# Moving the odd layer's gate-row sums into the preceding FFN's down projection, with the finished gate row parked in DRAM, plus retimed side work

A Trainium2 kernel in Tile, reviewed for correctness before it was run.

## The reference

~~~python
import math
import jax
import jax.numpy as jnp
from jax import lax
import numpy as np
D_MODEL = 1024
BATCH = 1
SEQ = 512
DEPTH = 2
CHUNK = 64
QBLK = 128
POOL_WINDOWS = (2, 4, 8, 16)
POOL_GROUP = D_MODEL // 8
POOL_WIDTH = POOL_GROUP * len(POOL_WINDOWS)
DSA_HEADS = 8
DSA_HEAD_DIM = D_MODEL // 16
DSA_WIDTH = DSA_HEADS * DSA_HEAD_DIM
KV_RANK = D_MODEL // 8
IDX_HEADS = 4
IDX_DIM = D_MODEL // 16
TOPK_MAX = 256
MIX_WIDTH = POOL_WIDTH + DSA_WIDTH
EVEN_SPLITS = (POOL_WIDTH,
               POOL_WIDTH + DSA_WIDTH,
               POOL_WIDTH + DSA_WIDTH + KV_RANK,
               POOL_WIDTH + DSA_WIDTH + KV_RANK + IDX_HEADS * IDX_DIM,
               POOL_WIDTH + DSA_WIDTH + KV_RANK + IDX_HEADS * IDX_DIM + IDX_DIM)
EVEN_IN = EVEN_SPLITS[-1] + IDX_HEADS
GDN_HEADS = 8
GDN_HEAD_DIM = D_MODEL // GDN_HEADS
GDN_WIDTH = GDN_HEADS * GDN_HEAD_DIM
SHORT_CONV = 4
ODD_SPLITS = (3 * GDN_WIDTH, 4 * GDN_WIDTH, 4 * GDN_WIDTH + GDN_HEADS)
ODD_IN = 4 * GDN_WIDTH + 2 * GDN_HEADS
D_FF = (8 * D_MODEL // 3) // 128 * 128
FFN_CONV = 3
DEEPNORM_ALPHA = (2 * DEPTH) ** 0.25
DEEPNORM_BETA = (8 * DEPTH) ** -0.25
LN_EPS = 1e-5
RMS_EPS = 1e-6
N_EVEN = (DEPTH + 1) // 2
N_ODD = DEPTH // 2
kernel_name = 'hybrid_pool_dsa_gdn_convffn_trunk'
def layer_norm(x, g, b):
    xf = x.astype(jnp.float32)
    mu = xf.mean(-1, keepdims=True)
    var = jnp.square(xf - mu).mean(-1, keepdims=True)
    return ((xf - mu) * lax.rsqrt(var + LN_EPS) * g + b).astype(x.dtype)
def rms_norm(x, g):
    xf = x.astype(jnp.float32)
    return (xf * lax.rsqrt(jnp.mean(xf * xf, -1, keepdims=True) + RMS_EPS) * g).astype(x.dtype)
def l2_norm(x):
    xf = x.astype(jnp.float32)
    return xf * lax.rsqrt(jnp.sum(xf * xf, -1, keepdims=True) + RMS_EPS)
def causal_dwconv(x, w):
    k = w.shape[0]
    return lax.conv_general_dilated(
        x, w[:, None, :], window_strides=(1,), padding=[(k - 1, 0)],
        dimension_numbers=('NWC', 'WIO', 'NWC'), feature_group_count=x.shape[-1])
def adaln_post_norm(x, c, mod_w, mod_b, ln_g, ln_b, sublayer):
    mod = jax.nn.silu(c) @ mod_w + mod_b
    shift, scale, gate = jnp.split(mod[:, None, :], 3, axis=-1)
    y = sublayer(x * (1.0 + scale) + shift)
    return layer_norm(DEEPNORM_ALPHA * x + gate * y, ln_g, ln_b)
def pool_mixer(u, w_pool, scale):
    b, s, _ = u.shape
    ug = u.reshape(b, s, len(POOL_WINDOWS), POOL_GROUP)
    cs = jnp.pad(jnp.cumsum(ug.astype(jnp.float32), axis=1), ((0, 0), (1, 0), (0, 0), (0, 0)))
    t = jnp.arange(1, s + 1)
    means = []
    for gi, win in enumerate(POOL_WINDOWS):
        lo = jnp.maximum(t - win, 0)
        cnt = (t - lo).astype(jnp.float32)
        means.append((cs[:, 1:, gi] - cs[:, lo, gi]) / cnt[None, :, None])
    pooled = jnp.stack(means, axis=2).astype(u.dtype) - ug
    y = jnp.einsum('bsgc,gcd->bsgd', pooled, w_pool)
    return y.reshape(b, s, POOL_WIDTH) * scale
def dsa_attention(q, ckv, q_idx, k_idx, w_idx, w_uk, w_uv):
    b, s, h, dh = q.shape
    topk = min(TOPK_MAX, s // 4)
    nblk = s // QBLK
    q_lat = jnp.einsum('bshd,hrd->bshr', q, w_uk)
    w_idx = w_idx * (IDX_HEADS ** -0.5 * IDX_DIM ** -0.5)
    key_chunk = jnp.arange(s) // CHUNK
    def blocks(t):
        return jnp.moveaxis(t.reshape((b, nblk, QBLK) + t.shape[2:]), 1, 0)
    def attend(args):
        ql, qi, wi, pos = args
        qchunk = pos // CHUNK
        rel = jax.nn.relu(jnp.einsum('bthd,bsd->bths', qi, k_idx).astype(jnp.float32))
        score = jnp.einsum('bths,bth->bts', rel, wi.astype(jnp.float32))
        adm = key_chunk[None, :] <= qchunk[:, None]
        score = jnp.where(adm[None], score, -jnp.inf)
        _, sel = lax.top_k(score, topk)
        kv_sel = jax.vmap(lambda cb, ib: cb[ib])(ckv, sel)
        valid = (sel // CHUNK) <= qchunk[None, :, None]
        logits = jnp.einsum('bthr,btkr->bthk', ql, kv_sel).astype(jnp.float32) * dh ** -0.5
        logits = jnp.where(valid[:, :, None, :], logits, -jnp.inf)
        p = jax.nn.softmax(logits, axis=-1).astype(kv_sel.dtype)
        return jnp.einsum('bthk,btkr->bthr', p, kv_sel)
    qpos = jnp.arange(s).reshape(nblk, QBLK)
    o = lax.map(attend, (blocks(q_lat), blocks(q_idx), blocks(w_idx), qpos))
    o = jnp.moveaxis(o, 0, 1).reshape(b, s, h, KV_RANK)
    return jnp.einsum('bshr,hrd->bshd', o, w_uv)
def pool_dsa_mixer(h, w_in, pool_w, pool_scale, kv_norm, w_uk, w_uv, w_out):
    b, s, _ = h.shape
    proj = h @ w_in
    u, q, ckv, qi, ki, wi = jnp.split(proj, EVEN_SPLITS, axis=-1)
    y_pool = pool_mixer(u, pool_w, pool_scale)
    y_dsa = dsa_attention(q.reshape(b, s, DSA_HEADS, DSA_HEAD_DIM), rms_norm(ckv, kv_norm),
                          qi.reshape(b, s, IDX_HEADS, IDX_DIM), ki, wi, w_uk, w_uv)
    y = jnp.concatenate([y_pool, y_dsa.reshape(b, s, DSA_WIDTH)], axis=-1)
    return y @ w_out
def gated_delta_rule(q, k, v, beta, g):
    b, s, h, dk = q.shape
    dv = v.shape[-1]
    n = s // CHUNK
    def to_chunks(t):
        t = t.astype(jnp.float32).reshape((b, n, CHUNK, h) + t.shape[3:])
        return jnp.moveaxis(t, 3, 1)
    q, k, v, beta, g = [to_chunks(t) for t in (q, k, v, beta, g)]
    q = q * dk ** -0.5
    gc = jnp.cumsum(g, axis=-1)
    ar = jnp.arange(CHUNK)
    strict = ar[:, None] > ar[None, :]
    incl = ar[:, None] >= ar[None, :]
    diff = gc[..., :, None] - gc[..., None, :]
    dec_strict = jnp.where(strict, jnp.exp(jnp.where(strict, diff, 0.0)), 0.0)
    dec_incl = jnp.where(incl, jnp.exp(jnp.where(incl, diff, 0.0)), 0.0)
    kb = k * beta[..., None]
    a = jnp.einsum('bhncd,bhnsd->bhncs', kb, k) * dec_strict
    eye = jnp.eye(CHUNK, dtype=jnp.float32)
    t_mat = lax.linalg.triangular_solve(a + eye, jnp.broadcast_to(eye, a.shape),
                                        left_side=True, lower=True, unit_diagonal=True)
    u = t_mat @ (v * beta[..., None])
    w = t_mat @ (kb * jnp.exp(gc)[..., None])
    attn = jnp.einsum('bhncd,bhnsd->bhncs', q, k) * dec_incl
    q_dec = q * jnp.exp(gc)[..., None]
    k_dec = k * jnp.exp(gc[..., -1:] - gc)[..., None]
    chunk_decay = jnp.exp(gc[..., -1])
    xs = tuple(jnp.moveaxis(t, 2, 0) for t in (q_dec, k_dec, u, w, attn, chunk_decay))
    def step(state, inp):
        qd, kd, uc, wc, at, cd = inp
        v_new = uc - wc @ state
        o = qd @ state + at @ v_new
        state = state * cd[..., None, None] + jnp.swapaxes(kd, -1, -2) @ v_new
        return state, o
    s0 = jnp.zeros((b, h, dk, dv), jnp.float32)
    _, o = lax.scan(step, s0, xs)
    return jnp.transpose(o, (1, 0, 3, 2, 4)).reshape(b, s, h, dv)
def gdn_mixer(h, w_in, conv_w, a_log, dt_bias, out_norm, w_out):
    b, s, _ = h.shape
    proj = h @ w_in
    qkv, gate, beta_raw, a_raw = jnp.split(proj, ODD_SPLITS, axis=-1)
    qkv = jax.nn.silu(causal_dwconv(qkv, conv_w))
    q, k, v = [t.reshape(b, s, GDN_HEADS, GDN_HEAD_DIM) for t in jnp.split(qkv, 3, axis=-1)]
    beta = jax.nn.sigmoid(beta_raw.astype(jnp.float32))
    g = -jnp.exp(a_log.astype(jnp.float32)) * jax.nn.softplus(a_raw.astype(jnp.float32) + dt_bias)
    o = gated_delta_rule(l2_norm(q), l2_norm(k), v, beta, g)
    o = rms_norm(o, out_norm) * jax.nn.silu(gate.reshape(b, s, GDN_HEADS, GDN_HEAD_DIM).astype(jnp.float32))
    return o.reshape(b, s, GDN_WIDTH).astype(h.dtype) @ w_out
def conv_ffn(h, w_up, conv_w, conv_b, w_down):
    up = causal_dwconv(h @ w_up, conv_w) + conv_b
    a, v = jnp.split(up, 2, axis=-1)
    return (jax.nn.silu(a) * v) @ w_down
def setup_inputs(seed: int = 0) -> dict:
    key = jax.random.key(seed)
    keys = iter(jax.random.split(key, 64))
    def nrm(shape, std):
        return std * jax.random.normal(next(keys), shape, jnp.float32)
    d = D_MODEL
    ne, no, nl = N_EVEN, N_ODD, DEPTH
    mod_std = 0.5 * d ** -0.5
    x = nrm((BATCH, SEQ, d), 1.0)
    c = nrm((BATCH, d), 1.0)
    e_mod_w = nrm((ne, d, 3 * d), mod_std)
    e_mod_b = nrm((ne, 3 * d), 0.01)
    e_w_in = nrm((ne, d, EVEN_IN), d ** -0.5)
    e_pool_w = nrm((ne, len(POOL_WINDOWS), POOL_GROUP, POOL_GROUP), POOL_GROUP ** -0.5)
    e_pool_scale = 1.0 + nrm((ne, POOL_WIDTH), 0.1)
    e_kv_norm = 1.0 + nrm((ne, KV_RANK), 0.05)
    e_w_uk = nrm((ne, DSA_HEADS, KV_RANK, DSA_HEAD_DIM), KV_RANK ** -0.5)
    e_w_uv = nrm((ne, DSA_HEADS, KV_RANK, DSA_HEAD_DIM), KV_RANK ** -0.5)
    e_w_out = nrm((ne, MIX_WIDTH, d), DEEPNORM_BETA * MIX_WIDTH ** -0.5)
    e_ln_g = 1.0 + nrm((ne, d), 0.05)
    e_ln_b = nrm((ne, d), 0.01)
    o_mod_w = nrm((no, d, 3 * d), mod_std)
    o_mod_b = nrm((no, 3 * d), 0.01)
    o_w_in = nrm((no, d, ODD_IN), d ** -0.5)
    o_conv_w = nrm((no, SHORT_CONV, 3 * GDN_WIDTH), SHORT_CONV ** -0.5)
    o_a_log = jnp.log(1.0 + 15.0 * jax.random.uniform(next(keys), (no, GDN_HEADS), jnp.float32))
    dt = jnp.exp(jax.random.uniform(next(keys), (no, GDN_HEADS), jnp.float32,
                                    math.log(1e-3), math.log(1e-1)))
    o_dt_bias = dt + jnp.log(-jnp.expm1(-dt))
    o_out_norm = 1.0 + nrm((no, GDN_HEAD_DIM), 0.05)
    o_w_out = nrm((no, GDN_WIDTH, d), DEEPNORM_BETA * GDN_WIDTH ** -0.5)
    o_ln_g = 1.0 + nrm((no, d), 0.05)
    o_ln_b = nrm((no, d), 0.01)
    f_mod_w = nrm((nl, d, 3 * d), mod_std)
    f_mod_b = nrm((nl, 3 * d), 0.01)
    f_w_up = nrm((nl, d, 2 * D_FF), d ** -0.5)
    f_conv_w = nrm((nl, FFN_CONV, 2 * D_FF), FFN_CONV ** -0.5)
    f_conv_b = nrm((nl, 2 * D_FF), 0.01)
    f_w_down = nrm((nl, D_FF, d), DEEPNORM_BETA * D_FF ** -0.5)
    f_ln_g = 1.0 + nrm((nl, d), 0.05)
    f_ln_b = nrm((nl, d), 0.01)
    return {'x': x, 'c': c,
            'e_mod_w': e_mod_w, 'e_mod_b': e_mod_b, 'e_w_in': e_w_in, 'e_pool_w': e_pool_w,
            'e_pool_scale': e_pool_scale, 'e_kv_norm': e_kv_norm, 'e_w_uk': e_w_uk, 'e_w_uv': e_w_uv,
            'e_w_out': e_w_out, 'e_ln_g': e_ln_g, 'e_ln_b': e_ln_b,
            'o_mod_w': o_mod_w, 'o_mod_b': o_mod_b, 'o_w_in': o_w_in, 'o_conv_w': o_conv_w,
            'o_a_log': o_a_log, 'o_dt_bias': o_dt_bias, 'o_out_norm': o_out_norm, 'o_w_out': o_w_out,
            'o_ln_g': o_ln_g, 'o_ln_b': o_ln_b,
            'f_mod_w': f_mod_w, 'f_mod_b': f_mod_b, 'f_w_up': f_w_up, 'f_conv_w': f_conv_w,
            'f_conv_b': f_conv_b, 'f_w_down': f_w_down, 'f_ln_g': f_ln_g, 'f_ln_b': f_ln_b}
def reference(x, c, e_mod_w, e_mod_b, e_w_in, e_pool_w, e_pool_scale, e_kv_norm, e_w_uk, e_w_uv,
              e_w_out, e_ln_g, e_ln_b, o_mod_w, o_mod_b, o_w_in, o_conv_w, o_a_log, o_dt_bias,
              o_out_norm, o_w_out, o_ln_g, o_ln_b, f_mod_w, f_mod_b, f_w_up, f_conv_w, f_conv_b,
              f_w_down, f_ln_g, f_ln_b):
    for layer in range(DEPTH):
        i = layer // 2
        if layer % 2 == 0:
            mixer = lambda h: pool_dsa_mixer(h, e_w_in[i], e_pool_w[i], e_pool_scale[i], e_kv_norm[i],
                                             e_w_uk[i], e_w_uv[i], e_w_out[i])
            x = adaln_post_norm(x, c, e_mod_w[i], e_mod_b[i], e_ln_g[i], e_ln_b[i], mixer)
        else:
            mixer = lambda h: gdn_mixer(h, o_w_in[i], o_conv_w[i], o_a_log[i], o_dt_bias[i],
                                        o_out_norm[i], o_w_out[i])
            x = adaln_post_norm(x, c, o_mod_w[i], o_mod_b[i], o_ln_g[i], o_ln_b[i], mixer)
        ffn = lambda h: conv_ffn(h, f_w_up[layer], f_conv_w[layer], f_conv_b[layer], f_w_down[layer])
        x = adaln_post_norm(x, c, f_mod_w[layer], f_mod_b[layer], f_ln_g[layer], f_ln_b[layer], ffn)
    return x
_drawn_inputs = setup_inputs
def setup_inputs(seed=0):
    import zlib
    import numpy as np
    out = dict(_drawn_inputs(seed))
    spreads = {}
    factors = {'e_mod_b': 8.0,
     'e_pool_scale': 7.636,
     'e_kv_norm': 8.0,
     'e_w_uk': 5.031,
     'e_ln_b': 5.7,
     'o_mod_b': 8.0,
     'o_a_log': 8.0,
     'o_dt_bias': 2.685,
     'o_out_norm': 8.0,
     'o_ln_b': 5.658,
     'f_mod_b': 8.0,
     'f_conv_b': 8.0,
     'f_ln_b': 3.76}
    for name, (base, spread) in spreads.items():
        noise = np.random.default_rng([zlib.crc32(name.encode()), seed]).standard_normal(out[name].shape)
        drawn = base * np.exp(spread * noise) if base else spread * noise
        out[name] = jnp.asarray(drawn.astype(out[name].dtype))
    for name, factor in factors.items():
        out[name] = (out[name] * factor).astype(out[name].dtype)
    return out
~~~

## The kernel before

This version passed the check below.

Parts that the change does not touch are left out, as marked.

~~~python
import math
from contextlib import ExitStack
import concourse.bass as bass
import concourse.tile as tile
from concourse import bass_utils, mybir
from concourse.masks import make_identity, make_lower_triangular, make_upper_triangular
from concourse._compat import with_exitstack
F32 = mybir.dt.float32
F32R = mybir.dt.float32r
AF = mybir.ActivationFunctionType
ALU = mybir.AluOpType
P = 128
S = 512
D = 1024
NB = S // P
KC = D // P
DFF = 2688
NF = DFF // P
ALPHA = 4.0 ** 0.25
LN_EPS = 1e-5
RMS_EPS = 1e-6
class Trunk:
    def __init__(self, ctx, tc, a, out, subs):
        self.tc, self.nc, self.a, self.out, self.subs = tc, tc.nc, a, out, subs
        pool = lambda name, **k: ctx.enter_context(tc.tile_pool(name=name, **k))
        self.const = pool("const", bufs=1)
        self.sm = pool("small", bufs=2)
        self.big = pool("big", bufs=1)
        self.psum = pool("psum", bufs=5, space=bass.MemoryType.PSUM)
        self.dram = pool("scratch", bufs=1, space=bass.MemoryType.DRAM)
        self.uid = 0
        self.started = None
        self.hold = None
        self.gens = []
        self.parts = {}
        self.turns = {}
        self.made = None
    def nm(self, s):
        self.uid += 1
        return f"{s}_{self.uid}"
    def after(self, inst, prev):
        self.tc.add_manual_dep(inst.ins, prev.ins.name, mybir.DependencyInfo(mybir.DependencyClass.NoSync, mybir.DependencyReason.DATA), reason="order")
    def behind(self, inst, prev):
        self.tc.add_manual_dep(inst.ins, prev.ins.name, mybir.DependencyInfo(mybir.DependencyClass.Sync, mybir.DependencyReason.DATA), reason="order")
    def go(self, gen, rate=1):
        item = [gen, rate]
        self.gens.append(item)
        return item
    def pump(self, n=1):
        for _ in range(n):
            for item in list(self.gens):
                for _ in range(item[1]):
                    if next(item[0], self) is self:
                        self.gens.remove(item)
                        break
    def drain(self):
        while self.gens:
            self.pump()
    BUFS = {"wr": 3, "wh": 5, "wl": 5, "h4": 8, "g4": 14, "t": 5, "c": 5, "x": 4, "xn": 2, "gate": 1, "mr": 2, "acc": 1}
    def b(self, tag, shape, dt=F32):
        return self.big.tile(shape, dt, tag=tag, name=self.nm(tag), bufs=self.BUFS[tag])
    def s(self, shape, tag, dt=F32, bufs=2):
        return self.sm.tile(shape, dt, tag=tag, name=self.nm(tag), bufs=bufs)
    def ps(self, tag="chain"):
        return self.psum.tile([P, 512], F32, tag=tag, name=self.nm(tag), bufs={"main": 4, "chain": 3, "side": 1}[tag])
    def split(self, src, shape, htag, ltag, lo_eng=None):
        nc = self.nc
        hi, lo = self.b(htag, shape, F32R), self.b(ltag, shape, F32R)
        nc.scalar.activation(hi, src, AF.Copy)
        (lo_eng or nc.vector).tensor_tensor(lo, src, hi.bitcast(F32), op=ALU.subtract)
        return hi, lo
    def mm3(self, ps, l, r, start, stop):
        mm = self.nc.tensor.matmul
        inst = mm(ps, l[0], r[0], start=start, stop=False)
        mm(ps, l[0], r[1], start=False, stop=False)
        mm(ps, l[1], r[0], start=False, stop=stop)
        return inst
    def load_w(self, src, c0, n=P, lo_eng=None, tags=("wh", "wl")):
        raw = self.b("wr", [P, KC, n])
        self.nc.sync.dma_start(raw, src[:, c0:c0 + n].rearrange("(k p) n -> p k n", p=P))
        return self.split(raw, [P, KC, n], *tags, lo_eng)
    def load_rows(self, src, r0, tags=("wh", "wl"), lo_eng=None):
        raw = self.b("wr", [P, D])
        self.nc.sync.dma_start(raw, src[r0:r0 + P, :])
        return self.split(raw, [P, D], *tags, lo_eng)
    FIRST = 5
    ORDER = [(t[0], int(t[1])) for t in ("g0 g1 g2 g3 g4 k0 k1 k2 k3 k4 k5 k6 k7 q0 q1 q2 q3 g5 "
                                         "q4 q5 q6 q7 v0 v1 v2 v3 v4 v5 v6 v7 g6 g7").split()]
    QUIET = [("q", 5), ("q", 6), ("q", 7), ("v", 0)]
    YS = [("v", 1), ("v", 3), ("v", 5), ("v", 6)]
    def tiles(self, kind):
        if kind == "f":
            return [(n * P, P) for f in range(NF) for n in (f, NF + f)]
        if kind == "o":
            col = {"g": 3 * D, "k": D, "q": 0, "v": 2 * D}
            return [(4 * D, 16)] + [(col[k] + n * P, P) for k, n in self.ORDER]
        return [(1152, P), (1280, P), (1408, 68), (1024, P)] + [(512 + j * P, P) for j in range(4)] + [(j * P, P) for j in (3, 2, 1, 0)]
    def prefetch(self, i, lo_eng=None):
        self.pre = []
        if i < len(self.subs):
            kind, l = self.subs[i]
            src = self.a[{"e": "e_w_in", "o": "o_w_in", "f": "f_w_up"}[kind]][l]
            self.pre = [self.load_w(src, *t, lo_eng) for t in self.tiles(kind)[:self.FIRST]]
    TURN = {0: 2, 2: 3}
    def proj(self, ps, w, h, cols=slice(0, S), ks=range(KC)):
        for k in ks:
            inst = self.mm3(ps[:, cols], [t[:, k, :] for t in w], [t[k // 2][:, k % 2, cols] for t in h], k == 0, k == KC - 1)
        return inst
    def projs(self, src, tiles, h, start=None, lo_eng=None):
        nc = self.nc
        first = self.FIRST if start is None else 4
        ws, pss = [], []
        if start is None:
            ws = self.pre
            pss = [self.ps("main" if n < 4 else "side") for n in range(first)]
# ... lines 116 to 120 left out
        else:
# ... lines 122 to 124 left out
            for b, nk in enumerate(self.BLOCKS):
                made += nk
                for t in tiles[len(ws):min(first, len(ws) + 2)]:
                    ws.append(self.load_w(src, *t, nc.gpsimd))
                    pss.append(self.ps("main" if len(pss) < 4 else "side"))
                todo = list(enumerate(zip(tiles, ws, pss)))
                late = b == len(self.BLOCKS) - 2
                if late:
                    next(start)
                for n, (t, w, p) in todo:
                    self.proj(p[:t[1]], w, h, ks=range(done[n], made))
                    done[n] = made
                if not late and b + 1 < len(self.BLOCKS):
                    next(start)
        AHEAD = 3 if self.kind == "o" else 2
        eng = lambda n: lo_eng[n] if isinstance(lo_eng, list) else lo_eng
        ahead = [self.load_w(src, *t, eng(first + n)) for n, t in enumerate(tiles[first:first + AHEAD])]
        for t, w, p in zip(tiles, ws, pss):
            if start is None:
                self.proj(p[:t[1]], w, h, slice(S // 2, S))
            yield p[:t[1]]
        for n in range(first, len(tiles)):
            m = tiles[n][1]
            p = self.ps("main")
            self.proj(p[:m], ahead.pop(0), h)
            if n + AHEAD < len(tiles):
                ahead.append(self.load_w(src, *tiles[n + AHEAD], eng(n + AHEAD)))
            yield p[:m]
    def load_x(self, tb, t, c):
        self.nc.sync.dma_start(t, self.a["x"][0, tb * P:(tb + 1) * P, c])
        return t
    def columns(self, parts, name):
        nc = self.nc
        st = self.s([P, P], "stage")
        inst = nc.gpsimd.memset(st, 0.0)
        if self.started is not None:
            self.after(inst, self.started)
        r = 0
        for ap, n in parts:
            nc.sync.dma_start(st[r:r + n, :], ap)
            r += n
        p = self.ps()
        nc.tensor.transpose(p[:, :P], st, self.ident)
        o = self.const.tile([P, r], F32, name=name)
        nc.vector.tensor_copy(o[:, :r], p[:, :r])
        return o
    def setup(self):
        nc, a, c = self.nc, self.a, self.const
        self.xs = [self.b("x", [P, D]) for _ in range(NB)]
        self.ident = c.tile([P, P], F32, name="ident")
        make_identity(nc, self.ident)
        self.junk = c.tile([P, P], F32, name="junk")
        nc.vector.memset(self.junk, 1.0)
        self.ones = c.tile([P, P], F32R, name="ones")
        nc.vector.tensor_copy(self.ones, self.junk)
        self.mhalf = c.tile([P, 32], F32, name="mhalf")
        nc.vector.memset(self.mhalf, -0.5)
        self.cs = self.columns([(a["c"][0].rearrange("(k p) -> k p", p=P), KC)], "cs")
        nc.scalar.activation(self.cs[:, :KC], self.cs[:, :KC], AF.Silu)
        kind, l = self.subs[0]
        self.pc0 = self.columns([(a[kind + "_mod_b"][l, 0:2 * D].rearrange("(r p) -> r p", p=P), 16)], "pc0")
        nc.vector.tensor_scalar(self.pc0[:, KC:], self.pc0[:, KC:], 1.0, None, op0=ALU.add)
    def params(self):
        a = self.a
        parts = []
        for i, (kind, l) in enumerate(self.subs):
            parts.append((a[kind + "_mod_b"][l, 0:2 * D].rearrange("(r p) -> r p", p=P), 16))
            parts.append((a[kind + "_ln_g"][l].rearrange("(r p) -> r p", p=P), 8))
            parts.append((a[kind + "_ln_b"][l].rearrange("(r p) -> r p", p=P), 8))
        self.pc = self.columns(parts, "pc")
    def mod_acc(self, i, j):
        nc = self.nc
        kind, l = self.subs[i]
        w = self.a[kind + "_mod_w"][l]
        kind = self.kind
        acc = self.b("acc", [P, D])
        for k in range(KC):
            c = self.cs[:, k:k + 1]
            n = D if kind == "f" else 512
            for q in range(D // n):
                part = acc[:, q * n:(q + 1) * n]
                raw = self.b("g4" if kind == "f" else "mr", [P, n])
                nc.sync.dma_start(raw, w[k * P:(k + 1) * P, j * D + q * n:j * D + (q + 1) * n])
                if self.mod_off_dve and (kind == "e" or q):
                    r = part if k == 0 else raw
                    inst = nc.scalar.activation(r, raw, AF.Copy, scale=c)
                    if k:
                        nc.gpsimd.tensor_tensor(part, part, r, op=ALU.add)
                    elif self.hold is not None:
                        self.after(inst, self.hold)
                elif k == 0:
                    nc.vector.tensor_scalar(part, raw, c, None, op0=ALU.mult)
                else:
                    nc.vector.scalar_tensor_tensor(part, raw, c, part, op0=ALU.mult, op1=ALU.add)
            yield
        return acc
    def mod_cols(self, i, j):
        nc = self.nc
        acc = yield from self.mod_acc(i, j)
        yield
        o = self.s([P, KC], f"modc{j}")
        for q in range(2):
            self.sum_rows(acc[:, q * 512:(q + 1) * 512], o[:, 4 * q:4 * q + 4])
            yield
        nc.vector.tensor_tensor(o, o, self.pc[:, 32 * i + 8 * j:32 * i + 8 * j + 8], op=ALU.add)
        return o
    def sum_rows(self, acc, out, tag="side"):
        n = out.shape[1]
        p = self.ps(tag)
        for k in range(n):
            self.nc.tensor.transpose(p[:, k * P:(k + 1) * P], acc[:, k * P:(k + 1) * P], self.ident)
        self.nc.vector.tensor_reduce(out, p[:, :n * P].rearrange("p (k n) -> p k n", n=P), op=ALU.add, axis=mybir.AxisListType.X)
    def mod_gb(self, i):
        nc = self.nc
        sc = yield from self.mod_cols(i, 1)
        sh = yield from self.mod_cols(i, 0)
        G = self.s([P, KC], "G")
        nc.vector.tensor_scalar(G, sc, 1.0, None, op0=ALU.add)
        B = sh
        if i > 0:
            c0 = 32 * (i - 1) + 16
            B = self.s([P, KC], "B")
            nc.vector.tensor_tensor(B, self.pc[:, c0 + 8:c0 + 16], G, op=ALU.mult)
            nc.vector.tensor_tensor(B, B, sh, op=ALU.add)
            nc.vector.tensor_tensor(G, G, self.pc[:, c0:c0 + 8], op=ALU.mult)
        self.GB = (G, B)
    def mod_gate(self, i):
        nc = self.nc
        kind, l = self.subs[i]
        acc = yield from self.mod_acc(i, 2)
        for q in range(2):
            row, part = self.b("mr", [1, 512]), acc[0:1, q * 512:(q + 1) * 512]
            nc.sync.dma_start(row, self.a[kind + "_mod_b"][l:l + 1, 2 * D + q * 512:2 * D + (q + 1) * 512])
            nc.gpsimd.tensor_tensor(part, part, row, op=ALU.add)
        g = self.b("gate", [P, D])
        for h in range(2):
            part = acc[:, h * 512:(h + 1) * 512]
            hi, lo = self.b("mr", [P, 512], F32R), self.b("mr", [P, 512], F32R)
            nc.scalar.activation(hi, part, AF.Copy)
            nc.gpsimd.tensor_tensor(lo, part, hi.bitcast(F32), op=ALU.subtract)
            yield
            p = self.ps("side")
            nc.tensor.matmul(p, self.ones, hi, start=True, stop=False)
            nc.tensor.matmul(p, self.ones, lo, start=False, stop=True)
            nc.scalar.activation(g[:, h * 512:(h + 1) * 512], p, AF.Copy)
        self.gate = g
    def side(self, i):
        yield from self.affine(i)
        yield from self.mod_gate(i)
        if i == 0:
            self.params()
        if i + 1 < len(self.subs):
            yield from self.mod_gb(i + 1)
    def new_h(self):
        return ([self.b("h4", [P, 2, S], F32R) for _ in range(4)], [self.b("h4", [P, 2, S], F32R) for _ in range(4)])
    def make_h(self, tb, xn, h):
        nc = self.nc
        G, B = self.GB
        cols = slice(tb * P, (tb + 1) * P)
        for q in range(2):
            p = self.ps()
            for c in range(4):
                k = 4 * q + c
                self.turned = nc.tensor.transpose(p[:, c * P:(c + 1) * P], xn[:, k * P:(k + 1) * P], self.ident)
                self.turns.setdefault(tb, self.turned)
            t = p.rearrange("p (c n) -> p c n", n=P)
            for c in range(4):
                k = 4 * q + c
                if tb == NB - 1 and q == 1:
                    nc.vector.tensor_scalar(t[:, c, :], t[:, c, :], G[:, k:k + 1], B[:, k:k + 1], op0=ALU.mult, op1=ALU.add)
                else:
                    nc.scalar.activation(t[:, c, :], t[:, c, :], AF.Identity, scale=G[:, k:k + 1], bias=B[:, k:k + 1])
            for j in range(2):
                hi, lo = h[0][2 * q + j][:, :, cols], h[1][2 * q + j][:, :, cols]
                nc.scalar.activation(hi, t[:, 2 * j:2 * j + 2, :], AF.Copy)
                self.made = nc.vector.tensor_tensor(lo, t[:, 2 * j:2 * j + 2, :], hi.bitcast(F32), op=ALU.subtract)
    BLOCKS = (2, 2, 1, 1, 1, 1)
    def start(self, h):
        nc = self.nc
        kind, l = self.subs[0]
        w = self.a[kind + "_mod_w"][l][:, :2 * D].rearrange("(k p) (j n) -> p k j n", p=P, j=2)
        k0 = 0
        for b, nk in enumerate(self.BLOCKS):
            n = nk * P
            cs = slice(k0 * P, k0 * P + n)
            for tb, x in enumerate(self.xs):
                nc.sync.dma_start(x[:, cs], self.a["x"][0, tb * P:(tb + 1) * P, cs])
            accs = {}
            m = 4 // nk
            for q in range(0, KC, m):
                raw = self.b("g4", [P, m, 2, n])
                for j in range(2):
                    nc.sync.dma_start(raw[:, :, j, :], w[:, q:q + m, j, cs])
                for k in range(q, q + m):
                    c = self.cs[:, k:k + 1]
                    off = k % 4 == 3
                    new = off not in accs
                    if new:
                        accs[off] = self.b("c", [P, 2, n])
                    acc = accs[off]
                    if off:
                        r = acc if new else self.b("c", [P, 2, n])
                        nc.scalar.activation(r, raw[:, k - q], AF.Copy, scale=c)
                        if not new:
                            self.started = nc.gpsimd.tensor_tensor(acc, acc, r, op=ALU.add)
                    elif new:
                        nc.vector.tensor_scalar(acc, raw[:, k - q], c, None, op0=ALU.mult)
                    else:
                        nc.vector.scalar_tensor_tensor(acc, raw[:, k - q], c, acc, op0=ALU.mult, op1=ALU.add)
            acc = accs[False]
            nc.vector.tensor_tensor(acc, acc, accs[True], op=ALU.add)
            p = self.ps()
            for j in range(2):
                for k in range(nk):
                    nc.tensor.matmul(p[:, j * nk + k:j * nk + k + 1], acc[:, j, k * P:(k + 1) * P], self.ones[:, 0:1].bitcast(F32), start=True, stop=True)
            col = self.s([P, 2, nk], "sc")
            nc.vector.tensor_tensor(col, p[:, :2 * nk].rearrange("p (j k) -> p j k", j=2), self.pc0.rearrange("p (j k) -> p j k", j=2)[:, :, k0:k0 + nk], op=ALU.add)
            for k in range(nk):
# ... lines 343 to 347 left out
                hi, lo = (u[(k0 + k) // 2][:, (k0 + k) % 2, :] for u in h)
                self.hold = nc.scalar.activation(hi, t, AF.Copy)
                nc.vector.tensor_tensor(lo, t, hi.bitcast(F32), op=ALU.subtract)
            k0 += nk
            yield
    def residual(self, tb, q, ps, x=None):
        nc = self.nc
        c = slice(q * 512, (q + 1) * 512)
        if tb not in self.parts:
            self.parts[tb] = (self.s([P, 2, 6], "st", bufs=5), [])
        st, xs = self.parts[tb]
        if x is None:
            x = self.xs[tb][:, c]
        nc.vector.tensor_tensor(ps, ps, self.gate[:, c], op=ALU.mult)
        nc.vector.scalar_tensor_tensor(x, x, ALPHA, ps, op0=ALU.mult, op1=ALU.add)
        nc.vector.bn_stats(st[:, q, :], x)
        xs.append(x)
    def epilogue(self, i, tb, pair, h):
        nc = self.nc
        x = self.xs[tb]
        if tb == 0 and h is None:
            self.load_ln(i, "acc", "xn")
        halves = [slice(q * 512, (q + 1) * 512) for q in range(2)]
        for q in range(2):
            if pair[q] is not None:
                self.residual(tb, q, pair[q])
        st, xs = self.parts.pop(tb)
# ... lines 375 to 378 left out
        self.pow = nc.gpsimd.tensor_tensor(r, r, self.mhalf[:, 0:1], op=ALU.pow)
        if h is not None:
            m = self.s([P, 1], "nmr")
            nc.vector.tensor_scalar(m, mv[:, 0:1], r, -1.0, op0=ALU.mult, op1=ALU.mult)
# ... lines 383 to 385 left out
        else:
# ... lines 387 to 389 left out
            for c in halves:
                nc.vector.scalar_tensor_tensor(x[:, c], x[:, c], r, self.lnb[:, c], op0=ALU.mult, op1=ALU.add)
                nc.sync.dma_start(out[:, c], x[:, c])
    def load_ln(self, i, *tags):
        kind, l = self.subs[i]
        self.lng, self.lnb = (self.b(t, [P, D]) for t in tags)
        for t, n in ((self.lng, "_ln_g"), (self.lnb, "_ln_b")):
            self.nc.sync.dma_start(t, self.a[kind + n][l:l + 1, :].partition_broadcast(P))
    def affine(self, i):
        if i > 0:
            self.load_ln(i - 1, "gate", "acc")
            for n, x in enumerate(self.xs):
                inst = self.nc.gpsimd.tensor_tensor(x, x, self.lng, op=ALU.mult)
                if n == 0:
                    self.behind(inst, self.hold or self.made)
                yield
                self.nc.gpsimd.tensor_tensor(x, x, self.lnb, op=ALU.add)
                yield
    def ffn(self, i, l, h):
        nc, a = self.nc, self.a
        cw = self.columns([(a["f_conv_w"][l].rearrange("k (n p) -> (k n) p", p=P), 3 * 2 * NF)], f"cw{i}")
        cb = self.columns([(a["f_conv_b"][l].rearrange("(n p) -> n p", p=P), 2 * NF)], f"cb{i}")
        gs = [self.b("g4", [P, 2, S]) for _ in range((NF + 1) // 2)]
        self.go(self.side(i), 2)
        av = []
        tiles = self.tiles("f")
        for (c0, _), p in zip(tiles, self.projs(a["f_w_up"][l], tiles, h, self.begin)):
            n = c0 // P
            t = self.b("t", [P, S])
            nc.scalar.activation(t, p, AF.Identity, bias=cb[:, n:n + 1], scale=cw[:, 4 * NF + n:4 * NF + n + 1])
            for k in (1, 2):
                nc.vector.scalar_tensor_tensor(t[:, k:], p[:, :S - k], cw[:, 2 * NF * (2 - k) + n:2 * NF * (2 - k) + n + 1],
                                               t[:, k:], op0=ALU.mult, op1=ALU.add)
            av.append(t)
            if len(av) == 2:
                f = n - NF
                nc.scalar.activation(av[0], av[0], AF.Silu)
                nc.vector.tensor_tensor(gs[f // 2][:, f % 2, :], av[0], av[1], op=ALU.mult)
                av = []
                self.pump()
        self.drain()
        hn = self.new_h() if i + 1 < len(self.subs) else None
        pss = [[self.ps(("chain", "side", "main")[max(0, 2 * tb + q - 2) if 2 * tb + q < 4 else 2]) for q in range(2)] for tb in range(NB)]
        LAST = 5
        def mms(tb, q, f, w, g):
            return self.mm3(pss[tb][q], [t[:, f % 2, tb * P:(tb + 1) * P] for t in g],
                            [t[:, q * 512:(q + 1) * 512] for t in w], f == 0, f == NF - 1)
        late = []
        for j in range(len(gs)):
            n = min(2, NF - 2 * j)
            tag = ("wh", "wl") if j == 0 else ("h4", "h4") if j < len(gs) - 3 else ("g4", "g4")
            g = self.split(gs[j][:, :n, :], [P, n, S], *tag)
            for f in range(2 * j, 2 * j + n):
                w = self.load_rows(a["f_w_down"][l], f * P, ("wh", "wl") if f <= NF - LAST else ("g4", "g4"))
                if f < NF - LAST:
                    for tb in range(NB):
                        for q in range(2):
                            mms(tb, q, f, w, g)
                else:
                    late.append((f, w, g))
        self.prefetch(i + 1)
        turned = []
        for tb in range(NB):
            for q in range(2):
                for f, w, g in late:
                    inst = mms(tb, q, f, w, g)
                    if tb > 1 and hn is not None and (q, f) == (0, late[2][0]):
                        self.after(inst, turned[tb - 2])
            self.epilogue(i, tb, pss[tb], hn)
            turned.append(self.turned)
        return hn
    def run(self):
        self.setup()
        h = self.new_h()
        for i, (kind, l) in enumerate(self.subs):
            self.begin = self.start(h) if i == 0 else None
            self.kind = kind
            self.mod_off_dve = kind != "f"
            self.hold = None
            h = {"e": self.even, "o": self.odd, "f": self.ffn}[kind](i, l, h)
    def out_proj(self, i, wsrc, lhs):
        kept = self.BUFS["wh"]
# ... lines 472 to 477 left out
        for f in range(KC):
# ... lines 479 to 483 left out
            yield
        hn = self.hn = self.new_h() if i + 1 < len(self.subs) else None
        again = range(KC - kept)
        for f in again:
            w[f] = self.load_rows(wsrc, f * P, ("g4", "g4"), self.nc.gpsimd)
        turned = []
        for tb in (0, 1):
# ... lines 491 to 504 left out
    def out_proj2(self, i, wsrc, lhs, xs=None):
        pss = [[] for _ in range(NB)]
        def load(q, g, *tags):
            raw = self.b("wr", [P, 2, 512])
            self.nc.sync.dma_start(raw, wsrc[2 * g * P:(2 * g + 2) * P, q * 512:(q + 1) * 512].rearrange("(k p) n -> p k n", p=P))
            return self.split(raw, [P, 2, 512], *tags)
        def mms(tb, q, f, w):
            return self.mm3(pss[tb][q], lhs(tb, f), [t[:, f % 2, :] for t in w[f // 2]], f == 0, f == KC - 1)
        w = [load(0, g, "wh", "wl") for g in range(2)]
        for tb in range(NB):
            pss[tb].append(self.ps("main"))
            for f in range(KC):
                mms(tb, 0, f, w)
                if tb == 0 and f in (1, 3):
                    w.append(load(0, len(w), "wh", "wl"))
                if f == KC - 1:
                    self.residual(tb, 0, pss[tb][0], xs and xs(tb))
                yield
        hn = self.hn = self.new_h() if i + 1 < len(self.subs) else None
        w = [load(1, 0, "wh", "wl")] + [load(1, g, "g4", "g4") for g in range(1, 4)]
        turned = []
        for tb in range(NB):
            pss[tb].append(self.ps(("chain", "side", "main", "main")[tb]))
            for f in range(KC):
                inst = mms(tb, 1, f, w)
                if tb > 1 and f == 4:
                    self.after(inst, turned[tb - 2])
            if tb == NB - 1:
# ... lines 533 to 535 left out
    def even(self, i, l, h):
        nc, a = self.nc, self.a
        mm, tr = nc.tensor.matmul, nc.tensor.transpose
        NEG = -1e30
        PAD = 16
        kvn = self.s([P, P], "kvn", bufs=1)
        nc.sync.dma_start(kvn, a["e_kv_norm"][l:l + 1, :].partition_broadcast(P))
        psc = self.columns([(a["e_pool_scale"][l].rearrange("(g p) -> g p", p=P), 4)], "psc")
        inv = self.s([P, 16], "inv", bufs=1)
# ... lines 545 to 549 left out
        out = self.projs(a["e_w_in"][l], self.tiles("e"), h, self.begin, nc.gpsimd)
        qi = self.b("g4", [P, 2, S])
        for j in range(2):
            nc.scalar.activation(qi[:, j, :], next(out), AF.Copy)
        p = next(out)
        ki = self.b("t", [P, S])
# ... lines 556 to 646 left out
        TT = ("main", "chain", "chain", "chain")
        LT = ("main", "main", "chain", "chain")
# ... lines 649 to 737 left out
    def odd(self, i, l, h):
        nc, a = self.nc, self.a
        win = a["o_w_in"][l]
        H = 8
# ... lines 742 to 755 left out
        NH = NB * H
# ... lines 757 to 766 left out
        dram = lambda name, shape: self.dram.tile(shape, F32, name=name)
# ... lines 768 to 770 left out
        put = lambda d, hd, t: nc.sync.dma_start(d[:, :, hd * P:(hd + 1) * P].rearrange("t p d -> p t d"), t)
        def gate(hd, p):
            gt = self.b("t", [P, S])
            inst = nc.scalar.activation(gt, p, AF.Silu)
# ... lines 775 to 905 left out
        def invert():
# ... lines 907 to 909 left out
            for q in range(NB):
                r = slice(32 * q, 32 * q + 32)
                nc.sync.dma_start(As[r], ad[:, r, r])
            nc.vector.memset(Xs, 0.0)
            nc.vector.memset(Xs.rearrange("p i j -> p (i j)")[:, ::33], 1.0)
# ... lines 915 to 922 left out
            nc.vector.tensor_copy(As, Xs.rearrange("p i j -> p j i"))
            nc.sync.dma_start(x_d.rearrange("q b i j -> (q b) i j"), Xs)
            nc.sync.dma_start(xt_d.rearrange("q b i j -> (q b) i j"), As)
        Xc = []
        def y_chain(pr):
            if pr == 0:
                Xc.append(self.b("xn", [P, NH, 32]))
                for q in range(NB):
                    nc.sync.dma_start(Xc[0][32 * q:32 * q + 32], x_d[q].rearrange("b i j -> i b j"))
            Yt.extend(pairs(1))
            nc.gpsimd.memset(Yt[pr], 0.0)
            A, y = (t[pr].rearrange("p e t s -> p (e t) s") for t in (At, Yt))
            blocks = range(2 * NB)
            for q in range(NB):
                r = slice(32 * q, 32 * q + 32)
                nc.sync.dma_start(y[r, :, r], xt_d[q, 2 * NB * pr:2 * NB * (pr + 1)].rearrange("b i j -> i b j"))
            yield
            p = self.ps()
# ... lines 941 to 943 left out
            s1 = self.b("c", [P, 2 * NB, 2, 32])
            nc.scalar.activation(s1, p.rearrange("p (n a c) -> p n a c", a=2, c=32), AF.Copy)
            yield
            p = self.ps()
# ... lines 948 to 960 left out
            x64, z64 = (self.b("c", [64, 2 * NB, 64]) for _ in range(2))
            nc.scalar.activation(x64, w64(p), AF.Copy)
            nc.scalar.activation(z64, w64(q), AF.Copy, scale=-1.0)
            yield
            p = self.ps()
            for n in blocks:
                mm(c64(p, n), x64[:, n, :], z64[:, n, :], start=True, stop=True)
            nc.scalar.activation(y[:64, :, 64:], w64(p), AF.Copy)
        silus, late, self.exp, self.rows = [], [], None, ([], [])
        sel = self.b("xn", [H, H, P], F32R)
        nc.vector.tensor_copy(sel, self.ident[:H, :H].unsqueeze(2).to_broadcast([H, H, P]))
        lo = [nc.gpsimd] * (len(self.ORDER) + 1)
        for kind, n in self.QUIET:
            lo[1 + self.ORDER.index((kind, n))] = nc.vector
        side, todo = None, []
        with self.tc.manual_schedule(engines={mybir.EngineType.PE}):
            out = self.projs(win, self.tiles("o"), h, self.begin, lo)
            ba = self.b("c", [16, S])
            nc.scalar.activation(ba, next(out), AF.Copy)
            for kind, hd in self.ORDER:
                p = next(out)
                if kind == "g":
                    silus.append(gate(hd, p))
                    if hd == 0:
                        todo = scalars(ba, silus[0])
                        next(todo)
                    elif hd == 4:
                        for _ in todo:
                            pass
                        side = self.go(self.side(i))
                elif kind == "k":
                    conv(D + hd * P, p, kh(hd))
                    if hd < 3:
                        decays(range(3 * hd, min(H, 3 * hd + 3)))
                    if hd > 1:
                        silu()
                    self.go(k_chain(hd))
                elif kind == "q":
                    if hd % 2 == 0:
                        qT += pairs(1)
                    conv(hd * P, p, qh(hd))
                    silu()
                    self.go(q_chain(hd))
                    if hd == 2:
                        self.go(invert())
                    if hd == 7:
                        nc.vector.scalar_tensor_tensor(c2, br2, -1.0, eg, op0=ALU.mult, op1=ALU.mult)
                else:
                    v = conv(2 * D + hd * P, p)
                    silu()
                    self.go(v_chain(hd, v))
                    if hd == 0:
                        side[1] = 2
                    if hd == 3:
                        nc.vector.tensor_scalar(fq, fq, P ** -0.5, None, op0=ALU.mult)
                if (kind, hd) in self.YS:
                    self.go(y_chain(self.YS.index((kind, hd))))
                self.pump()
        self.drain()
        state = self.b("acc", [P, H, P])
        ys = {}
        def load(d, tag, tb):
            t = self.b(tag, [P, H, P])
            src = d[:, :, tb * P:(tb + 1) * P].rearrange("h p s -> p h s") if d is og_d else d[tb].rearrange("p (h d) -> p h d", d=P)
            for hs in (slice(0, 4), slice(4, H)) if tb == 0 and d is not og_d else (slice(0, H),):
                nc.sync.dma_start(t[:, hs, :], src[:, hs, :])
            return t
        def step(tb, grp, vb, kd, at):
            late = tb >= 2
            ps = lambda: self.ps("chain" if late else "main")
            hs = range(4 * grp, 4 * grp + 4)
            gs = slice(4 * grp, 4 * grp + 4)
            cs = slice(tb * P, (tb + 1) * P)
            col = lambda t, hd: t[:, tb * H + hd:tb * H + hd + 1]
            st, R = state[:, gs, :], vb[:, gs, :]
            if tb > 0:
# ... lines 1037 to 1045 left out
                for n, hd in enumerate(hs):
                    nc.scalar.activation(o[:, n, :], pc(p, n), AF.Copy, scale=col(eg, hd))
                yield
            p = ps()
            for n, hd in enumerate(hs):
                mm(pc(p, n), Y(hd)[:, tb, :], R[:, n, :], start=True, stop=True)
            vp = self.b("c", [P, 4, P])
            nc.scalar.activation(vp, v4(p), AF.Copy)
            yield
            if tb < NB - 1:
# ... lines 1056 to 1071 left out
        def out_norm(tb, o, og):
# ... lines 1073 to 1083 left out
            yield
            tag = "h4" if tb == 1 else "g4"
            yh, yl = self.b(tag, [P, KC, P], F32R), self.b(tag, [P, KC, P], F32R)
            for q in range(2):
# ... lines 1088 to 1091 left out
                nc.vector.scalar_tensor_tensor(t, v4(p), cw[:, 96:97], t, op0=ALU.mult, op1=ALU.mult)
                nc.scalar.activation(hi, t, AF.Copy)
                nc.vector.tensor_tensor(lo, t, hi.bitcast(F32), op=ALU.subtract)
            ys[tb] = (yh, yl)
# ... lines 1096 to 1099 left out
        for tb in range(NB):
# ... lines 1101 to 1104 left out
            for _ in range(3 if tb else 2):
                for gen in gens:
                    next(gen)
                    self.pump()
                    if 1 in ys and steps > 3:
                        steps -= 1
                        next(first)
            self.go(out_norm(tb, vb, og))
        for _ in range(steps):
            next(first)
            self.pump()
        self.drain()
        for _ in first:
            pass
        return self.hn
_INS = ["x", "c", "e_mod_w", "e_mod_b", "e_w_in", "e_pool_w", "e_pool_scale", "e_kv_norm", "e_w_uk", "e_w_uv", "e_w_out",
        "e_ln_g", "e_ln_b", "o_mod_w", "o_mod_b", "o_w_in", "o_conv_w", "o_a_log", "o_dt_bias", "o_out_norm", "o_w_out",
        "o_ln_g", "o_ln_b", "f_mod_w", "f_mod_b", "f_w_up", "f_conv_w", "f_conv_b", "f_w_down", "f_ln_g", "f_ln_b"]
@with_exitstack
def trunk_kernel(ctx: ExitStack, tc: tile.TileContext, a, out, subs=(("e", 0), ("f", 0), ("o", 0), ("f", 1))):
    Trunk(ctx, tc, a, out, subs).run()
def kernel(**inputs):
# ... lines 1127 to 1131 left out
    for name in _INS:
        arr = _np.ascontiguousarray(inputs[name])
        arrays[f"in_{name}_dram"] = arr
        aps[name] = nc.dram_tensor(f"in_{name}_dram", arr.shape, mybir.dt.from_np(arr.dtype), kind="ExternalInput").ap()
    out = nc.dram_tensor("out_0_dram", (1, S, D), F32, kind="ExternalOutput").ap()
# ... lines 1137 to 1141 left out
~~~

## The change

The odd (GDN) layer's side work competes with its projections, so part of it moves earlier. While the preceding FFN runs its down projection, `sums` accumulates the odd layer's gate modulation into the `acc` tile on VectorE, staging weights in the idle `t` buffers. The odd layer then reduces it to one row and stores that row in the DRAM tile `gate_d`. It frees `acc` and `gate` for the LayerNorm affine, and broadcasts the row back into a `gate` tile at the end. `LAG` and the later `side[1] = 2` spread the remaining steps so that PE does not wait for the modulation sums.

~~~diff
--- before.py
+++ after.py
@@ -34,8 +34,10 @@
         self.gens = []
         self.parts = {}
         self.turns = {}
         self.made = None
+        self.ahead = None
+        self.gate_d = self.dram.tile([1, D], F32, name="gate_d")
     def nm(self, s):
         self.uid += 1
         return f"{s}_{self.uid}"
     def after(self, inst, prev):
@@ -85,8 +87,9 @@
         return self.split(raw, [P, D], *tags, lo_eng)
     FIRST = 5
     ORDER = [(t[0], int(t[1])) for t in ("g0 g1 g2 g3 g4 k0 k1 k2 k3 k4 k5 k6 k7 q0 q1 q2 q3 g5 "
                                          "q4 q5 q6 q7 v0 v1 v2 v3 v4 v5 v6 v7 g6 g7").split()]
+    LAG = {"e": 1, "f": 1, "o": 3}
     QUIET = [("q", 5), ("q", 6), ("q", 7), ("v", 0)]
     YS = [("v", 1), ("v", 3), ("v", 5), ("v", 6)]
     def tiles(self, kind):
         if kind == "f":
@@ -191,22 +194,23 @@
             parts.append((a[kind + "_mod_b"][l, 0:2 * D].rearrange("(r p) -> r p", p=P), 16))
             parts.append((a[kind + "_ln_g"][l].rearrange("(r p) -> r p", p=P), 8))
             parts.append((a[kind + "_ln_b"][l].rearrange("(r p) -> r p", p=P), 8))
         self.pc = self.columns(parts, "pc")
-    def mod_acc(self, i, j):
+    def mod_acc(self, i, j, tag=None):
         nc = self.nc
         kind, l = self.subs[i]
         w = self.a[kind + "_mod_w"][l]
         kind = self.kind
+        tag = tag or ("g4" if kind == "f" else "mr")
         acc = self.b("acc", [P, D])
         for k in range(KC):
             c = self.cs[:, k:k + 1]
-            n = D if kind == "f" else 512
+            n = D if tag == "g4" else 512
             for q in range(D // n):
                 part = acc[:, q * n:(q + 1) * n]
-                raw = self.b("g4" if kind == "f" else "mr", [P, n])
+                raw = self.b(tag, [P, n])
                 nc.sync.dma_start(raw, w[k * P:(k + 1) * P, j * D + q * n:j * D + (q + 1) * n])
-                if self.mod_off_dve and (kind == "e" or q):
+                if kind == "e" or kind == "o" and q:
                     r = part if k == 0 else raw
                     inst = nc.scalar.activation(r, raw, AF.Copy, scale=c)
                     if k:
                         nc.gpsimd.tensor_tensor(part, part, r, op=ALU.add)
@@ -220,9 +224,10 @@
         return acc
     def mod_cols(self, i, j):
         nc = self.nc
         acc = yield from self.mod_acc(i, j)
-        yield
+        for _ in range(self.LAG[self.kind]):
+            yield
         o = self.s([P, KC], f"modc{j}")
         for q in range(2):
             self.sum_rows(acc[:, q * 512:(q + 1) * 512], o[:, 4 * q:4 * q + 4])
             yield
@@ -247,17 +252,19 @@
             nc.vector.tensor_tensor(B, self.pc[:, c0 + 8:c0 + 16], G, op=ALU.mult)
             nc.vector.tensor_tensor(B, B, sh, op=ALU.add)
             nc.vector.tensor_tensor(G, G, self.pc[:, c0:c0 + 8], op=ALU.mult)
         self.GB = (G, B)
-    def mod_gate(self, i):
+    def mod_gate(self, i, acc=None):
         nc = self.nc
         kind, l = self.subs[i]
-        acc = yield from self.mod_acc(i, 2)
+        keep = acc is not None
+        if not keep:
+            acc = yield from self.mod_acc(i, 2)
         for q in range(2):
             row, part = self.b("mr", [1, 512]), acc[0:1, q * 512:(q + 1) * 512]
             nc.sync.dma_start(row, self.a[kind + "_mod_b"][l:l + 1, 2 * D + q * 512:2 * D + (q + 1) * 512])
             nc.gpsimd.tensor_tensor(part, part, row, op=ALU.add)
-        g = self.b("gate", [P, D])
+        g = None if keep else self.b("gate", [P, D])
         for h in range(2):
             part = acc[:, h * 512:(h + 1) * 512]
             hi, lo = self.b("mr", [P, 512], F32R), self.b("mr", [P, 512], F32R)
             nc.scalar.activation(hi, part, AF.Copy)
@@ -265,11 +272,27 @@
             yield
             p = self.ps("side")
             nc.tensor.matmul(p, self.ones, hi, start=True, stop=False)
             nc.tensor.matmul(p, self.ones, lo, start=False, stop=True)
-            nc.scalar.activation(g[:, h * 512:(h + 1) * 512], p, AF.Copy)
+            if keep:
+                row = self.b("mr", [1, 512])
+                nc.scalar.activation(row, p[0:1], AF.Copy)
+                nc.sync.dma_start(self.gate_d[:, h * 512:(h + 1) * 512], row)
+            else:
+                nc.scalar.activation(g[:, h * 512:(h + 1) * 512], p, AF.Copy)
         self.gate = g
+    def sums(self, i):
+        self.ahead = yield from self.mod_acc(i, 2, "t")
     def side(self, i):
+        if self.ahead is not None:
+            yield from self.mod_gate(i, self.ahead)
+            self.ahead = None
+            yield from self.affine(i)
+            if i + 1 < len(self.subs):
+                yield from self.mod_gb(i + 1)
+            self.gate = self.b("gate", [P, D])
+            self.nc.sync.dma_start(self.gate, self.gate_d.partition_broadcast(P))
+            return
         yield from self.affine(i)
         yield from self.mod_gate(i)
         if i == 0:
             self.params()
@@ -434,8 +457,10 @@
         def mms(tb, q, f, w, g):
             return self.mm3(pss[tb][q], [t[:, f % 2, tb * P:(tb + 1) * P] for t in g],
                             [t[:, q * 512:(q + 1) * 512] for t in w], f == 0, f == NF - 1)
         late = []
+        if i + 1 < len(self.subs) and self.subs[i + 1][0] == "o":
+            self.go(self.sums(i + 1))
         for j in range(len(gs)):
             n = min(2, NF - 2 * j)
             tag = ("wh", "wl") if j == 0 else ("h4", "h4") if j < len(gs) - 3 else ("g4", "g4")
             g = self.split(gs[j][:, :n, :], [P, n, S], *tag)
@@ -444,10 +469,12 @@
                 if f < NF - LAST:
                     for tb in range(NB):
                         for q in range(2):
                             mms(tb, q, f, w, g)
+                    self.pump()
                 else:
                     late.append((f, w, g))
+        self.drain()
         self.prefetch(i + 1)
         turned = []
         for tb in range(NB):
             for q in range(2):
@@ -1008,9 +1035,9 @@
                 else:
                     v = conv(2 * D + hd * P, p)
                     silu()
                     self.go(v_chain(hd, v))
-                    if hd == 0:
+                    if hd == 1:
                         side[1] = 2
                     if hd == 3:
                         nc.vector.tensor_scalar(fq, fq, P ** -0.5, None, op0=ALU.mult)
                 if (kind, hd) in self.YS:
~~~

## The check

The check is the build for the chip, then a run in the instruction-level simulator with its race detector on. The run must end, and the outputs must be finite and agree with the reference within bounds. The ways it can end:

A. it passes
B. a data race: two accesses to the same memory (SBUF, PSUM or DRAM) that nothing orders, a PSUM bank conflict among them
C. a semaphore race: a wait that different increments can meet, or an increment or clear that is not ordered with a wait and can change what the wait sees
D. deadlock or hang: instructions wait on each other for ever, whether the build finds the cycle, the simulator stops, or the run times out
E. NaN or inf turns up in an output or on the way
F. wrong values: finite, but they differ from the reference by more than the check allows
G. a read of memory that was never written or still holds another tile's data, or an access out of bounds
H. the build refuses the kernel: no space, an operand or instruction that the hardware rules do not allow, or a check of the builder such as low-precision accumulation
I. the chip stops the program with an error

## The review, before the run

**`acc` (one buffer), the main risk.** The tile from `sums` now lives from the FFN at i=1 into the odd layer.
- Its predecessor in the FFN is the `acc` of `mod_cols(2, 0)`. The `self.drain()` before the down projection has emitted that tile's last readers.
- Its readers are the Pool bias add, the two `hi` copies and the two `lo` subtractions in `mod_gate(i, self.ahead)`.
- The next `acc` tile is `lnb` in `load_ln(i - 1, "gate", "acc")`, emitted after those readers because the new `side` runs `mod_gate` before `affine`. The reverse order would have emitted those readers after `lnb`.
- Then come two `mod_cols` tiles, and `state` after the drain.
- An earlier `acc` user in the unshown part of `odd`, before the side work starts at g4, could deadlock. No shown line has one.

**Trip counts.** `mod_acc` yields 8 times. The down loop pumps once for each f < NF-LAST = 16, so the generator ends on the ninth pump. The `self.drain()` before `self.prefetch(i + 1)` closes it anyway. `self.ahead` is therefore set, and `self.kind` is still "f" throughout, so all 16 pieces take the VectorE branch. With tag "t", n = 512, and k = 0 writes both halves of `acc`, so nothing is read unwritten. Pieces fit `t` slots exactly ([P, 512]).

**Side steps in the odd layer.** Yields are 2 (gate) + 8 (affine) + 2·(8+3+2) = 36, so 37 calls. Pumps at rate 1 from g4 to v0 give 19, and nine at rate 2 from v1 give 18, for 37. The drain after the loop covers any miscount.

**`self.gate`.** It is None between `mod_gate` and the broadcast. Its only reader is `residual`, reached through the output projection after the drain. During the FFN, `sums` leaves it alone, so the FFN epilogue keeps its own gate.

**`gate` (one buffer).** The order is FFN gate, `lng`, then the new gate. `lng` is last read by the fourth affine multiply, emitted before the new tile. No cycle.

**`mr` (two buffers).** The order is row, row, hi0, lo0, rowA, hi1, lo1, rowB. rowA needs hi0's slot, free after the Pool subtraction and the first matmul; its own write waits for the second matmul anyway. lo1 can take rowA's slot after the store DMA. No step waits on later PE work, which matters because PE is in program order there.

**PSUM "side" (one bank).** The fifth projection, g3, used it and `gate(3, p)` reads it before side work begins at g4. The gate matmul pairs are start/stop groups, each evacuated before the next allocation. In the FFN the eight down-projection banks are all taken, and `sums` uses no PSUM.

**`gate_d`.** Two [1, 512] stores cover all of [1, D]. The broadcast load is emitted after both, and the framework tracks DRAM tiles, as the passing kernel already relies on for `x_d` and `xt_d`. This matters because the Trainium skill's "DMA: Bandwidth & Descriptors" page says a shared queue does not order a read after a write. The DRAM tile has its own name, as the other scratch tiles do. `partition_broadcast(P)` on a [1, N] DRAM pattern is already used for the norm parameters; calling it directly on a tile is new, a small build risk.

**Values.** `mod_acc(2, 2, "t")` reads `o_mod_w` columns from 2D, and `mod_gate` adds the matching `o_mod_b` slice to partition 0. The ones matmul puts the same column sum on every partition, so `p[0:1]` is the full gate row and the broadcast restores what the old copy held. The PSUM read and the SBUF row write are fp32.

**Unchanged branches.** `kind == "e" or kind == "o" and q` equals the old `mod_off_dve` test. `affine` still has its `behind` edge to `self.made`. For i = 0, 1 and 3, `self.ahead` is None and the old path runs.

Least trusted: the one-buffer `acc` held across the layer boundary, since parts of `odd` are not shown.

A 88%, B 2%, C 1%, D 4%, E 0.5%, F 1.5%, G 1%, H 1.5%, I 0.5%

Forecast: A.

## The result

The version passed the check. It also gave the right result on a Trainium2 chip.

## An earlier try

An earlier version of this change deadlocked:

~~~text
DeadlockException: Deadlock detected!
Tile acc_1035_5482 (needed by I-5484, InstDMACopy from kernel.py::420) is waiting for a slot of tag 'acc' of pool 'big' (bufs=1); all of that tag's slots are held by acc_833_4206.
Tile side_1027_5438 (needed by I-5439, InstMatmult from kernel.py::274) is waiting for a slot of tag 'side' of pool 'psum' (bufs=1); all of that tag's slots are held by side_1009_5157.
Tile wh_1047_5568 (needed by I-5570, InstActivation from kernel.py::71) is waiting for a slot of tag 'wh' of pool 'big' (bufs=5); all of that tag's slots are held by wh_1011_5280, wh_1014_5286, wh_1017_5292, wh_1038_5513, wh_943_4801.
Tile wr_1069_5728 (needed by I-5729, InstDMACopy from kernel.py::82) is waiting for a slot of tag 'wr' of pool 'big' (bufs=3); all of that tag's slots are held by wr_1046_5566, wr_1054_5621, wr_1062_5676.
If the tiles on a line above must be live at the same time, raise bufs= for their tag or give some of them another tag.
  line 1165, in kernel: with tile.TileContext(nc, schedule_with_timeline_sim=True) as tc:
~~~

From that version to this one:

~~~diff
--- before.py
+++ after.py
@@ -1005,23 +1005,22 @@
             ba = self.b("c", [16, S])
             nc.scalar.activation(ba, next(out), AF.Copy)
             for kind, hd in self.ORDER:
                 p = next(out)
                 if kind == "g":
                     silus.append(gate(hd, p))
                     if hd == 0:
                         todo = scalars(ba, silus[0])
                         next(todo)
-                    elif hd == 1:
-                        side = self.go(self.side(i))
                     elif hd == 4:
                         for _ in todo:
                             pass
+                        side = self.go(self.side(i))
                 elif kind == "k":
                     conv(D + hd * P, p, kh(hd))
                     if hd < 3:
                         decays(range(3 * hd, min(H, 3 * hd + 3)))
                     if hd > 1:
                         silu()
                     self.go(k_chain(hd))
                 elif kind == "q":
                     if hd % 2 == 0:
@@ -1031,19 +1030,19 @@
                     self.go(q_chain(hd))
                     if hd == 2:
                         self.go(invert())
                     if hd == 7:
                         nc.vector.scalar_tensor_tensor(c2, br2, -1.0, eg, op0=ALU.mult, op1=ALU.mult)
                 else:
                     v = conv(2 * D + hd * P, p)
                     silu()
                     self.go(v_chain(hd, v))
-                    if hd == 2:
+                    if hd == 1:
                         side[1] = 2
                     if hd == 3:
                         nc.vector.tensor_scalar(fq, fq, P ** -0.5, None, op0=ALU.mult)
                 if (kind, hd) in self.YS:
                     self.go(y_chain(self.YS.index((kind, hd))))
                 self.pump()
         self.drain()
         state = self.b("acc", [P, H, P])
         ys = {}
~~~

## Which parts matter

Each of these was run through the same check:

- the change without its part at lines 269 to 438 (from `nc.scalar.activation(g[:, h * 512:(h + 1) * 512], p, AF.Copy)`) of the kernel before: passed the check
- the change without its part at lines 448 to 1012 (from `else:`) of the kernel before: deadlocked ("DeadlockException: Deadlock detected! / Tile mr_1109_6063 (needed by I-6064, InstDMACopy from kernel.py::211) is waiting for a slot of tag 'mr' of pool 'big' (bufs=2); all of that tag's slots are held by mr_1098_5993, mr_1099_5996. / Tile acc_1028_5496 (needed by I-5498, InstDMACopy from kernel.py::420) is waiting for a slot of tag 'acc' of pool 'big' (bufs=1); all of that tag's slots are held by acc_1004_5325.")

## Why

**`side` PSUM bank against the start of the side work.** The bank has one buffer, and `projs` gives it to the fifth opening projection. In the odd layer that is g3, after `(4 * D, 16)`, g0, g1 and g2. Its second-half matmuls are emitted only when g3 is asked for, and `gate(3, p)` reads it then. This version creates the generator under `elif hd == 4`, after that read.

The earlier try created it at g1, and it deadlocked. Counting `nm` names, with the left-out lines assumed to name one tile in g0's trip (`ba` is named before the `main` tiles, since `projs` runs first at `next(out)`):
- main 1005–1008, side_1009, three loads 1010–1018, then 1019–1021 for the `t` of g0, that one tile and the `t` of g1;
- the side's first step at g1, `mr` 1022–1025;
- g2's `t` 1026, then side_1027 in g2's pump.

In code order, the holder side_1009 comes first, then the waiter I-5439 (the `self.ones, hi` matmul), then g3's second-half matmuls and read. PE is under `manual_schedule`, so the later matmuls stand behind I-5439, while I-5439 needs the bank they must finish with. The count goes on to acc_1035 as `lnb`, whose DMA is I-5484. It waits for acc_833, which fits the `sums` tile: the second half's `hi` and `lo` copies out of it need `mr` slots that are freed only after the blocked matmuls. The `wh` and `wr` lines fit as weight loads backed up behind PE.

**`acc` across the layer boundary.** The tile must be finished, and `self.ahead` set, before the odd layer's `side` takes its first step. Sixteen pumps in the down loop against nine needed, then `self.drain()`, ensure that. With both removed (and the `hd == 1` line restored to `hd == 0`), the run deadlocked.

By the code, `sums` then starts in g0's pump. The same name count, less 17 names no longer made in the FFN, puts its tile at acc_1004, the reported holder. At g4 it has had five of nine steps, so `side` finds `self.ahead` None and takes the old path. That path emits `lnb` (acc_1028, line 420) and then a third `acc` tile, with `mr` pieces loaded at line 211. `sums` sets `self.ahead` at k3, too late, so layer 3's `side` would read acc_1004.

In code order: acc_1004, `lnb`, the third `acc` tile and its `mr` pieces, then layer 3's bias rows in `mr`. `lnb` waits for acc_1004's last reader. That reader needs an `mr` row behind the pieces, and the pieces wait for the third `acc` tile behind `lnb`. The two reported lines, `acc` and `mr`, fit this cycle.

**Order inside the new `side`.** `mod_gate` runs before `affine`, so the readers of the sums precede `lnb`. The reverse order would put the `acc` holder's readers after the waiter (not run).

**`gate_d`.** Two stores fill both halves before `self.gate_d.partition_broadcast(P)` is emitted. In the code shown, `self.gate` is read only by `residual`, after the drain. The pass covers this.

**What the runs leave open.** Dropping the early sums, the row store and the new `side` branch also passed, so the `mod_acc` tag argument, `LAG` and the later rate change do no harm without them. No run separates pump from drain; by the code the drain alone would finish `sums`. Nothing shows which `LAG` values or rates are needed, and no timing is shown.

## On a chip

The version also gave the right result on a Trainium2 chip, so the simulator's pass is backed by a real run. What one run cannot prove is the ordering of the `gate_d` load after its two stores on every run: the Trainium skill's "DMA: Bandwidth & Descriptors" page says a shared engine or queue does not order them, so it rests on the semaphore waits that the framework generates.

## The review in hindsight

The forecast was right. The deciding step was "The fifth projection, g3, used it and `gate(3, p)` reads it before side work begins at g4": the earlier try, which began at g1, deadlocked on that bank.

The ranking is open to doubt, though both deadlocked variants also list `acc`. The review named `acc` as least trusted because of unshown lines and gave the `side` bank a short paragraph without saying how narrow the margin is. Starting one `g` trip after g0 rather than four is enough to matter: a start at g1 fails.

It also said of the down loop that `self.drain()` "closes it anyway" without asking what happens if both pump and drain are absent. The code answers that: `side` tests `self.ahead` once, on its first step, and a late value lingers until the next layer. The run without those lines deadlocked.

## What to carry to other kernels

When side work is interleaved with an engine kept in code order, find the trip in which it first asks for each one-buffer tile and check that the previous holder's last use, on any engine, has already been emitted. When a generator hands over a tile through an attribute that another generator tests once, make sure the first is finished before the second starts, with a drain or a counted number of pumps. In a deadlock report with several lines, look for a line whose waiter runs on the in-order engine and whose holder still has uses later in the code than that waiter on the same engine; the others may only be queued behind it.
